# A change to a kernel

A Trainium2 kernel in raw Bass. Each change is traced through the code before it is run; then its result is given, and at the end why.

## The inputs

From the reference program:

~~~python
D_MODEL = 1024
BATCH = 1
SEQ = 1024
DEPTH = 1
DEC_BATCH = 8
DEC_SEQ = 1
PAST_LEN = 8192
PAGE_SIZE = 128
H_MLSTM = 4
DK_MLSTM = D_MODEL // 8
DV_MLSTM = D_MODEL // 8
W_MLSTM = H_MLSTM * DV_MLSTM
H_RET = 4
DK_RET = D_MODEL // 8
DV_RET = D_MODEL // 8
W_RET = H_RET * DV_RET
MIX_WIDTH = W_MLSTM + W_RET
CHUNK = 128
ROPE_BASE = 10000.0
EPS = 1e-6
PEER_HEADS = 8
PEER_NKEYS = 128
PEER_EXPERTS = PEER_NKEYS * PEER_NKEYS
PEER_QDIM = 256
PEER_HALF = PEER_QDIM // 2
PEER_TOPK = 16
PEER_BLOCK = 128
OFF_MQ = 0
OFF_MK = OFF_MQ + H_MLSTM * DK_MLSTM
OFF_MV = OFF_MK + H_MLSTM * DK_MLSTM
OFF_MO = OFF_MV + W_MLSTM
OFF_MI = OFF_MO + W_MLSTM
OFF_MF = OFF_MI + H_MLSTM
OFF_RQ = OFF_MF + H_MLSTM
OFF_RK = OFF_RQ + H_RET * DK_RET
OFF_RV = OFF_RK + H_RET * DK_RET
OFF_RG = OFF_RV + W_RET
PROJ_WIDTH = OFF_RG + W_RET
kernel_name = 'hymba_mlstm_retention_peer_step'
_drawn_inputs = setup_inputs
def setup_inputs(seed: int = 0) -> dict:
    key = jax.random.key(seed)
    ks = jax.random.split(key, 20)
    nrm = jax.random.normal
    f32 = jnp.float32
    return {
        'x_prompt': nrm(ks[0], (BATCH, SEQ, D_MODEL), f32),
        'x_sample': nrm(ks[1], (DEC_BATCH, DEC_SEQ, D_MODEL), f32),
        'state_mlstm_C': 0.1 * nrm(ks[2], (DEPTH, DEC_BATCH, H_MLSTM, DK_MLSTM, DV_MLSTM), f32),
        'state_mlstm_n': 0.1 * nrm(ks[3], (DEPTH, DEC_BATCH, H_MLSTM, DK_MLSTM), f32),
        'state_mlstm_m': nrm(ks[4], (DEPTH, DEC_BATCH, H_MLSTM), f32),
        'state_ret_S': nrm(ks[5], (DEPTH, DEC_BATCH, H_RET, DK_RET, DV_RET), f32),
        'pos_sample': jnp.full((DEC_BATCH,), PAST_LEN, dtype=jnp.int32),
        'rms_mix_g': 1.0 + 0.02 * nrm(ks[6], (DEPTH, D_MODEL), f32),
        'w_in': nrm(ks[7], (DEPTH, D_MODEL, PROJ_WIDTH), f32) * D_MODEL ** -0.5,
        'b_igate': 0.1 * nrm(ks[8], (DEPTH, H_MLSTM), f32),
        'b_fgate': jnp.linspace(3.0, 6.0, H_MLSTM, dtype=f32)[None, :] + 0.01 * nrm(ks[9], (DEPTH, H_MLSTM), f32),
        'norm_mlstm_g': 1.0 + 0.02 * nrm(ks[10], (DEPTH, W_MLSTM), f32),
        'norm_ret_g': 1.0 + 0.02 * nrm(ks[11], (DEPTH, W_RET), f32),
        'w_out': nrm(ks[12], (DEPTH, MIX_WIDTH, D_MODEL), f32) * MIX_WIDTH ** -0.5,
        'rms_ffn_g': 1.0 + 0.02 * nrm(ks[13], (DEPTH, D_MODEL), f32),
        'w_query': nrm(ks[14], (DEPTH, D_MODEL, PEER_HEADS * PEER_QDIM), f32) * D_MODEL ** -0.5,
        'sub_keys': nrm(ks[15], (DEPTH, PEER_HEADS, 2, PEER_NKEYS, PEER_HALF), f32) * PEER_HALF ** -0.5,
        'peer_u': nrm(ks[16], (DEPTH, PEER_EXPERTS, D_MODEL), f32) * D_MODEL ** -0.5,
        'peer_v': nrm(ks[17], (DEPTH, PEER_EXPERTS, D_MODEL), f32) * PEER_HEADS ** -0.5,
        'rms_final_g': 1.0 + 0.02 * nrm(ks[18], (D_MODEL,), f32),
    }
def setup_inputs(seed=0):
    import zlib
    import numpy as np
    out = dict(_drawn_inputs(seed))
    spreads = {}
    factors = {'norm_mlstm_g': 37.76, 'norm_ret_g': 35.83, 'rms_final_g': 23.774, 'rms_ffn_g': 16.07}
    for name, (base, spread) in spreads.items():
        noise = np.random.default_rng([zlib.crc32(name.encode()), seed]).standard_normal(out[name].shape)
        drawn = base * np.exp(spread * noise) if base else spread * noise
        out[name] = __import__('jax').numpy.asarray(drawn.astype(out[name].dtype))
    for name, factor in factors.items():
        out[name] = (out[name] * factor).astype(out[name].dtype)
    return out
~~~

## The kernel

This version passes the check below. Parts that the changes do not touch are left out, as marked.

~~~python
from contextlib import ExitStack
import numpy as np
import concourse.bass as bass
from concourse import mybir
F32 = mybir.dt.float32
F32R = mybir.dt.float32r
U32 = mybir.dt.uint32
BF16 = mybir.dt.bfloat16
I32 = mybir.dt.int32
ALU = mybir.AluOpType
ACT = mybir.ActivationFunctionType
AX = mybir.AxisListType
P = 128
D = 1024
ND = D // P
SEQ = 1024
NC = SEQ // P
NS = 8
T = SEQ + NS
NT = NC + 1
H = 4
EPS = 1e-6
SCALE = float(P) ** -0.5
PH, NK, TOPK = 8, 128, 16
GROUPS = [range(0, 4), range(4, NC), range(NC, NT)]
SUB = 64
DENSE = 768
TG = DENSE // P
GT = NC - TG
NG = GT * P
NU = NG + NS
NV1 = 16
TL = TG // 2
CH = DENSE // 2
NSUB = DENSE // SUB
# ... lines 36 to 41 left out
LOW = -3.0e38
# ... lines 43 to 48 stand in the diff
    def __init__(self, eng, sem, start=0):
        self.eng, self.sem, self.n, self.start = eng, sem, 0, start
        self.loop, self.per = None, 0
# ... lines 52 to 66 left out
    def mark(self, ins):
        ins.then_inc(self.sem, 1)
        self.n += 1
# ... lines 70 to 75 stand in the diff
            return ctx.enter_context(nc.sbuf_tensor(name, shape, dt, side=side))
        def ps(ctx, name, shape=(P, 512), dt=F32):
            return ctx.enter_context(nc.psum_tensor(name, list(shape), dt))
        held = {}
        live = [top.enter_context(ExitStack())]
        def sem(name):
# ... lines 82 to 127 stand in the diff
        hx = sb(st, "hx", [P, P + 1])
# ... lines 129 to 156 left out
        wifh, wifl = (sb(st, "wif_" + x, [P, ND, 2 * H], F32R) for x in ("hi", "lo"))
# ... lines 158 to 168 left out
        pb = ps(st, "pb", (P, 1024))
        pp = [ps(st, f"pp{i}") for i in range(2)]
        pt, pS, pA, pU = (ps(st, f"p{i}") for i in "tSAU")
        names = ("xn xt hi lo ss0 sq ms root0 rstd0 gain_in ident_in whi wlo w_free pj_done pj_out tr_done tr_out "
                 "rot_done s_done sd_done ka_done a_done h_done u_done c_done kb_done up_done cs_done hs_done "
                 "heads_done root_done var_done preset ang_done sin_done chain bc_done arg_done dm_done "
                 "gain_w wif_hi wif_lo pre_done pre_out z_done e1_done e2_done rows_done cols_ps cols_out dec_ps "
                 "exp_out out_c out_m gate_in ret_in ml_in cs_in out_cs").split()
        S = {n: sem("h_" + n) for n in names}
        x_in = [sem(f"h_x_in{t}") for t in range(NT)]
        w_in = [sem(f"h_w_in{i}") for i in range(RAW)]
        TC = T // 3
# ... lines 181 to 186 stand in the diff
            return H + hd if hd < H else hd - H
        @block.sync
        def _(sp):
# ... lines 190 to 207 left out
            for kb in range(RAW, 2 * ND):
                sp.wait_ge(S["wlo"], kb - RAW + 1)
                w_load(kb)
                if kb == ND:
# ... lines 212 to 214 left out
                    sp.dma_start(neg[:, :], A["neg"]).then_inc(S["ml_in"], 16)
                    sp.dma_start(selneg[:, :, :], A["selneg"]).then_inc(S["ml_in"], 16)
# ... lines 217 to 222 stand in the diff
                h, W, src = hd % H, (P if hd < H else P + 1), A["csr" if hd < H else "csm"]
                nc.gpsimd.dma_start(cs[:, :, 0:W], src[:, h]).then_inc(S["cs_in"], 16)
# ... lines 225 to 243 left out
        def _(pe):
# ... lines 245 to 255 left out
            def project(m, blocks):
# ... lines 257 to 264 left out
                tok, dst = slice(t * P, t * P + r), pp[m % 2][:r, :]
                for k in blocks:
                    if i == 0:
# ... lines 268 to 274 stand in the diff
                        last.then_inc(S["w_free"], 1)
# ... lines 276 to 289 left out
            def gate_inputs(c):
# ... lines 291 to 296 left out
                for g in range(2):
# ... lines 298 to 304 stand in the diff
                pe.wait_ge(S["rows_done"], 1)
# ... lines 306 to 377 left out
        def _(act):
# ... lines 379 to 422 left out
            for m in range(NTILE):
# ... lines 424 to 471 left out
                else:
                    if hd:
                        act.wait_ge(S["hs_done"], hd)
                    else:
# ... lines 476 to 481 stand in the diff
            v = nc.vector
            ch = Chain(dve, S["chain"])
# ... lines 484 to 488 left out
            def x_low(m):
                if m >= NT:
                    return
# ... lines 492 to 499 stand in the diff
# ... lines 500 to 505 left out
                v.tensor_scalar(ss[:, s], ss[:, s], 1.0 / D, EPS, ALU.mult, ALU.add).then_inc(S["ms"], 1)
# ... lines 507 to 649 left out
            for n in range(NTILE):
# ... lines 651 to 661 left out
                if t < NC:
# ... lines 663 to 701 left out
# ... lines 702 to 707 stand in the diff
                        if hd >= 2:
                            dve.wait_ge(S["out_c"], 16 * (hd - 1))
# ... lines 710 to 745 left out
# ... lines 746 to 776 stand in the diff
                sp.wait_ge(x2_done, 2 * t + 2)
                sp.dma_start(x2_dram[t * P:t * P + r, :], x2[:r, t % 2, :]).then_inc(x2_saved[t % 2], 16)
                sp.wait_ge(hn_done, t + 1)
                if t >= TG:
                    sp.dma_start(hs_dram[(t - TG) * P:(t - TG) * P + r, :], mix[:r, t, :]).then_inc(hs_out, 16)
                if t + 2 < NT:
# ... lines 783 to 788 stand in the diff
        @block.tensor
        def _(pe):
            mm, tp = nc.tensor.matmul, nc.tensor.transpose
# ... lines 792 to 800 left out
            def out(t):
                r = rows(t)
                pe.wait_ge(ml_done, t + 1)
                for n in range(2):
                    u = 2 * t + n
# ... lines 806 to 818 stand in the diff
# ... lines 819 to 833 left out
        def _(act):
            ac = nc.scalar.activation
# ... lines 836 to 844 left out
            def h_high(t):
                r = rows(t)
                act.wait_ge(h_done, t + 1)
# ... lines 848 to 856 stand in the diff
# ... lines 857 to 859 left out
                ac(mix[:r, t, :], x2[:r, t % 2, :], ACT.Square, accum_out=ss[:r, t:t + 1]).then_inc(sq_done, 1)
                act.wait_ge(ms_done, t + 1)
# ... lines 862 to 867 stand in the diff
# ... lines 868 to 875 left out
            def h_low(t):
# ... lines 877 to 879 left out
                v.tensor_tensor(hn_lo[:, :, s], ph[:, :].rearrange("p (k n) -> p k n", k=ND)[:, :, 0:r],
# ... lines 881 to 890 stand in the diff
# ... lines 891 to 902 left out
                v.scalar_tensor_tensor(mix[:r, t, :], x2[:r, t % 2, :], rstd[:r, t:t + 1], gr[:r, :], ALU.mult,
                                       ALU.mult).then_inc(hn_done, 1)
# ... lines 905 to 916 stand in the diff
    gate_tok = sb(own, "gate_tok", [P, NG])
    pu = [ps(own, f"u_p{g}") for g in range(2)]
    u_in, a_out = ([sem(f"{x}{i}") for i in range(2)] for x in ("u_in", "a_out"))
    uhi_done, ulo_done, up_done, gelu_done, iota_in = (
        sem(n) for n in ("uhi_done", "ulo_done", "up_done", "gelu_done", "iota_in"))
    def u_load(sp, e, s, first=False):
# ... lines 923 to 936 left out
    def u_unit(pe, e, s, g):
        mm = nc.tensor.matmul
# ... lines 939 to 949 left out
    def u_gelu(act, e, s, g, half):
        act.wait_ge(up_done, 2 * e + g + 1)
# ... lines 952 to 957 stand in the diff
        posn = sb(both, "posn", [P, NT, PH, TOPK], U32)
        picks = sb(both, "picks", [PH * NS, 4, TOPK], U32)
# ... lines 960 to 968 stand in the diff
            cand = sb(st, "cand", [P, 4, TOPK * TOPK])
            crest = sb(st, "crest", [P, 4, TOPK * TOPK])
            qs = sb(st, "qs", [P, 2, PH, PH * NS])
# ... lines 972 to 987 stand in the diff
                        sp.wait_ge(wqlo_done, h + 1)
                        sp.dma_start(wq[:, :, :], A["w_query"][h + 1]).then_inc(wq_in, 16)
# ... lines 990 to 1002 left out
            def _(pe):
# ... lines 1004 to 1052 left out
            def _(act):
                def query_high(h):
                    act.wait_ge(wq_in, 16 * h + 16)
# ... lines 1056 to 1062 stand in the diff
                    for c in range(3):
# ... lines 1064 to 1086 left out
            def _(dve):
# ... lines 1088 to 1092 left out
                def query_low(h):
                    dve.wait_ge(wqhi_done, h + 1)
# ... lines 1095 to 1101 stand in the diff
# ... lines 1102 to 1155 left out
                v.tensor_copy(spare[:, :], zero1[:, :]).then_inc(picks_done, 1)
# ... lines 1157 to 1172 stand in the diff
            E0 = E_TOPK
# ... lines 1174 to 1177 left out
            def _(sp):
                for e in range(E0, E0 + E_DECODE):
                    u_load(sp, e + 2, e % 2)
                    a_store(sp, e, e % 2)
            @block.tensor
            def _(pe):
# ... lines 1184 to 1224 left out
            def _(dve):
# ... lines 1226 to 1244 left out
                for i, t in enumerate(ORDER):
# ... lines 1246 to 1262 left out
                    if i >= PET:
                        dve.wait_ge(oh_done, i + 1)
# ... lines 1265 to 1295 stand in the diff
            with pe.Fori(0, NSUB // 2) as j:
                for s in range(2):
                    for n in range(NSTEP):
                        i, b = (2 * j + s) * NSTEP + n, n % 2
                        pe.wait_ge(hot1, i + 1)
                        pe.wait_ge(hot2, i + 2)
                        for k in range(STEP):
                            if k % HALF == 0:
                                pe.wait_ge(bank_out, 2 * i + k // HALF + 1)
                            last = nc.tensor.matmul(pg[2 * b + k // HALF][:, (k % HALF) * NK:(k % HALF + 1) * NK],
                                                    one2[:, b, k, :], one1[:, b, k, :], start=True, stop=True)
                            if k == HALF - 1:
                                last.then_inc(bank_full, 1)
                        last.then_inc(step_done, 1)
                        if n % 2:
                            u_unit(pe, G0 + 4 * j + 2 * s + n // 4, n // 4, n // 2 % 2)
# ... lines 1312 to 1317 stand in the diff
                    for n in range(NSTEP):
                        i, b = (2 * j + s) * NSTEP + n, n % 2
                        for c in range(2):
                            if c == 0:
                                act.wait_ge(bank_full, i + 1)
# ... lines 1323 to 1329 stand in the diff
                            p, half = n // 4, G0 // 2 + 2 * j + s
                            e = G0 + 4 * j + 2 * s + p
# ... lines 1332 to 1337 stand in the diff
            dve.sem_inc(hot2, 1)
            dve.wait_ge(iota_in, 16)
            io = iota[:, :].unsqueeze(1).broadcast_to([P, STEP, NK])
            with dve.Fori(0, NSUB // 2) as j:
                for s in range(2):
                    for n in range(NSTEP):
# ... lines 1344 to 1351 left out
                        v.tensor_tensor(one2[:, b], raw[:, :, :], col[2], ALU.mult).then_inc(hot2, 1)
                        if n % 4 == 3:
# ... lines 1354 to 1360 stand in the diff
        dots = sb(st, "s_dots", [P, NU])
        wd = sb(st, "s_wd", [P, NS, NS])
        py = [ps(st, f"s_y{i}") for i in range(2)]
# ... lines 1364 to 1378 left out
        def _(pool):
            pool.wait_ge(idx_done, 1)
            for n in range(NU):
# ... lines 1382 to 1387 stand in the diff
            for n in range(NS):
                pool.wait_ge(dot_done, NU - RING + n + 1)
                gather(NU + n, A["peer_v"], NG + n)
            for n in range(NV1):
                if n < RING:
                    pool.wait_ge(y_done, 1)
                else:
                    pool.wait_ge(add_done, n - RING + 1)
                gather(NU + NS + n, A["peer_v"], n)
        @block.sync
        def _(sp):
            sp.dma_start(hr[:, :, :], hs_dram[0:NG, :].rearrange("(t p) d -> p t d", p=P)).then_inc(hr_in, 16)
            def two(j):
                for p in range(2):
                    u_load(sp, 2 * j + p + 2, p)
                    a_store(sp, 2 * j + p, p)
            two(J0)
            sp.dma_start(ys[:, :], x2_dram[SEQ:T, :]).then_inc(x_in, 16)
# ... lines 1406 to 1415 stand in the diff
                for p in range(2):
                    for g in range(2):
                        u_unit(pe, 2 * j + p, p, g)
            with pe.Fori(J0, JG + 1) as j:
                pair(j)
            pe.wait_ge(wd_done, 1)
            for n in range(NS):
                pe.wait_ge(row_in[n], 16 * (NU // RING + 1))
                for i in range(2):
                    last = nc.tensor.matmul(py[i][:NS, :], wd[:, n, :], ring[:, n, i * 512:(i + 1) * 512],
                                            start=(n == 0), stop=(n == NS - 1))
            last.then_inc(y_done, 1)
            with pe.Fori(JG + 1, J1) as j:
                pair(j)
        @block.scalar
        def _(act):
            def pair(j, more=True):
                for p in range(2):
                    for g in range(2):
                        u_gelu(act, 2 * j + p, p, g, j)
                    if more:
                        u_high(act, 2 * j + p + 2, p, j + 1)
            with act.Fori(J0, JG) as j:
                pair(j)
            act.wait_ge(dot_done, NU)
            nc.scalar.activation(dots[:, :], dots[:, :], ACT.Gelu).then_inc(act_done, 1)
            with act.Fori(JG, J1 - 1) as j:
                pair(j)
            pair(J1 - 1, more=False)
        @block.vector
        def _(dve):
# ... lines 1447 to 1493 left out
            dve.wait_ge(y_done, 1)
            dve.wait_ge(x_in, 16)
# ... lines 1496 to 1502 stand in the diff
    SLOTS = 4
    NQ = NP // SLOTS
# ... lines 1505 to 1513 stand in the diff
        y = sb(st, "y_rows", [P, 2, TL, D])
        gf = sb(st, "g_final", [P, D])
        junk = sb(st, "y_junk", [P, D])
# ... lines 1517 to 1523 stand in the diff
                sem("y_" + n) for n in ("x_in", "gf_in", "ones", "wf", "whi", "wlo", "vhi", "vlo", "mm", "ev", "sq",
                                        "ms", "root", "rstd", "done", "out", "add"))
        FINISH = [[*range(TL), TL, TL + 1], [TL, *range(TL)]]
        def row_of(g, i):
            if i < TL:
                return y[:, g, i, :]
            return ys[:, :] if i > TL else yt[:, g, :]
# ... lines 1531 to 1547 stand in the diff
            for n in range(NG - NV1):
                if n >= RING:
                    pool.wait_ge(add_done, n - RING + 1)
                nc.gpsimd.indirect_dma_start(
                    out=ring[:, n % RING, :], out_offset=None, in_=A["peer_v"],
                    in_offset=bass.IndirectOffsetOnAxis(ap=idx[:, NV1 + n:NV1 + n + 1], axis=0)
# ... lines 1554 to 1561 stand in the diff
            for g in range(2):
                sp.dma_start(y[:, g], x2_dram[g * N:(g + 1) * N, :].rearrange("(t p) d -> p t d", p=P)).then_inc(x_in, 16)
# ... lines 1564 to 1605 left out
        def _(act):
# ... lines 1607 to 1617 stand in the diff
                for r in range(SLOTS):
# ... lines 1619 to 1647 left out
        def _(dve):
            v = nc.vector
# ... lines 1650 to 1667 stand in the diff
                v.tensor_tensor(wl[:, s], wf[:, :, :], wh[:, s].bitcast(F32), ALU.subtract).then_inc(wlo_done, 1)
# ... lines 1669 to 1735 left out
    idx = np.arange(P)[:, None]
# ... lines 1737 to 1788 left out
OUTPUTS = {"y": (T, D), "cm": (H, P, P + 1), "csm": (H, P, NS, P + 1), "m": (H, 1 + NS), "cr": (H, P, P), "csr": (H, P, NS, P)}
# ... lines 1790 to 1795 left out
    A = {k[3:]: nc.dram_tensor(k, v.shape, mybir.dt.from_np(v.dtype), kind="ExternalInput").ap()
         for k, v in arrays.items()}
    O = {k: nc.dram_tensor(f"out_{k}", s, F32, kind="ExternalOutput").ap() for k, s in OUTPUTS.items()}
# ... lines 1799 to 1805 left out
~~~

## The check

Each version is built for the chip and then run in the instruction-level simulator with its race detector on. The run must end, and the outputs must be finite and agree with the reference within bounds. A version can fail by a data race, a semaphore race, a deadlock, NaN or inf, wrong values, a read of memory that it has not written, or a refusal by the build. The simulator fills memory that was never written with NaN and refuses most reads of bytes that still belong to an earlier tile. The race detector takes semaphore waits and drains, with what follows from them, as order. Queue order serves between TensorE's matmuls and transposes, except in the row-tile case below; on another engine it does not order a compute instruction's write after an earlier compute instruction's read, whatever the distance. It also counts as data races, when nothing orders them, two engines on one PSUM bank and 32-partition quadrant, reads included; two matmuls from different row tiles of one tiling mode into one bank and quadrant; and two Pool instructions in which different Q7 cores both read or both write the same 16 partitions, the cores being counted from each operand's start partition. A wait on an engine's compute instruction covers its earlier compute instructions. Most reads of SBUF or PSUM bytes last written under another tensor's name are refused, padding included.

## Change 1, to the kernel above

~~~diff
--- before.py
+++ after.py
@@ -43,6 +43,7 @@
 PROJ = 3 * P + 8
 K0, V0 = P, 2 * P
 NEG = -1.0e30
+SLOT = 2 * D + 4 * TL * P
 def rows(t):
     return P if t < NC else NS
 class Chain:
@@ -70,6 +71,29 @@
         return self.n
     def wait(self, n):
         self.eng.wait_ge(self.sem, self.value(n))
+class Query:
+    def __init__(self, late, late_r, keep):
+        self.raw = late[:, 0:2048].rearrange("p (k d) -> p k d", k=ND)
+        self.hi, self.lo = (late_r[:, n * 2048:(n + 1) * 2048].rearrange("p (k d) -> p k d", k=ND)
+                            for n in (1, 2))
+        self.keys = late[:, 6144:8192].rearrange("p (h s n) -> p h s n", s=2, n=NK)
+        self.wq_in, self.hi_done, self.lo_done, self.sk_in = (
+            keep(n) for n in ("wq_in", "wqhi_done", "wqlo_done", "sk_in"))
+class Pair:
+    def __init__(self, sem, s, raw):
+        N = TL * P
+        self.v = raw[:, 0:2 * D].rearrange("p (e d) -> p e d", d=D)
+        self.a = raw[:, 2 * D:2 * D + 2 * N].rearrange("p (e t) -> p e t", t=N)
+        self.g = raw[:, 2 * D + 2 * N:SLOT].rearrange("p (c e t) -> p c e t", e=2, t=SUB)
+        self.v_in, self.a_in, self.g_in = (sem(f"{x}{s}") for x in ("v_in", "a_in", "g_in"))
+    def load(self, sp, A, a_dram, g_dram, g, j):
+        N = TL * P
+        SG = N // SUB
+        sp.dma_start(self.v[:, :, :], A["peer_v"][bass.ds(j * 2 * P, 2 * P), :].rearrange("(e p) d -> p e d", p=P)
+                     ).then_inc(self.v_in, 16)
+        sp.dma_start(self.a[:, :, :], a_dram[bass.ds(2 * j, 2), :, g * N:(g + 1) * N].rearrange("e p t -> p e t")
+                     ).then_inc(self.a_in, 16)
+        sp.dma_start(self.g[:, :, :, :], g_dram[j, :, g * SG:(g + 1) * SG]).then_inc(self.g_in, 16)
 def build(nc, A, O):
     with ExitStack() as top:
         def sb(ctx, name, shape, dt=F32, side=None):
@@ -82,46 +106,65 @@
             if name not in held:
                 held[name] = live[0].enter_context(nc.semaphore(name))
             return held[name]
-        def retire():
-            clear("")
-            live[0].close()
+        def twin(ctx, name, shape):
+            with nc.sbuf_tensor(name + "_r", shape, F32R) as rounded:
+                pass
+            return rounded, sb(ctx, name, shape)
+        def keep(name):
+            return top.enter_context(nc.semaphore(name))
+        def expire():
+            old = list(held.values()), live[0]
             held.clear()
             live[0] = top.enter_context(ExitStack())
-        def clear(prefix):
-            with nc.Block() as block:
-                @block.vector
-                def _(dve):
-                    for name in held:
-                        if name.startswith(prefix):
-                            dve.sem_clear(held[name])
+            return old
         x2_dram = nc.dram_tensor("x2_scratch", (T, D), F32, kind="Internal").ap()
         hs_dram = nc.dram_tensor("hn_rows_scratch", (NG + NS, D), F32, kind="Internal").ap()
         g_dram = nc.dram_tensor("gate_scratch", (NK // 2, NK, NSUB, 2, SUB), F32, kind="Internal").ap()
         a_dram = nc.dram_tensor("act_scratch", (NK, P, DENSE), F32, kind="Internal").ap()
         picks_dram = nc.dram_tensor("picks_scratch", (PH * NS, 4, TOPK), U32, kind="Internal").ap()
         ident = sb(top, "ident", [P, P])
+        late_r, late = twin(top, "late", [P, NK * SUB])
+        first_query = Query(late, late_r, keep)
         with ExitStack() as up:
             with ExitStack() as mixer:
-                hn = mixer_stages(nc, A, O, mixer, up, sb, ps, sem, ident, x2_dram, hs_dram)
-            retire()
+                hn = mixer_stages(nc, A, O, mixer, up, sb, ps, sem, keep, expire, ident, x2_dram, hs_dram, twin, late_r, first_query)
+            old = expire()
             ys = sb(top, "ys", [NS, D])
             yt = sb(top, "yt", [P, GT, D])
             idx = sb(top, "row_idx", [P, NU], U32)
             wt = sb(top, "row_weight", [P, NG])
-            up_phase(nc, A, up, sb, ps, sem, ident, hn, x2_dram, hs_dram, g_dram, a_dram, ys, yt, idx, wt, picks_dram)
-        down_phase(nc, A, O, top, sb, ps, sem, x2_dram, g_dram, a_dram, ys, yt, idx, wt)
+            av = sb(top, "act_tile", [P, 2, DENSE])
+            up_phase(nc, A, up, sb, ps, sem, ident, hn, x2_dram, hs_dram, g_dram, a_dram, ys, yt, idx, wt, av, late, picks_dram,
+                     first_query, old)
+        down_phase(nc, A, O, top, sb, ps, sem, x2_dram, g_dram, a_dram, ys, yt, idx, wt, late)
 TOK = [0, 1, 2, 3, NC, 4, 5, 6, 7]
 NH = 2 * H
 NTILE = NH * NT
 RAW = 4
-def mixer_stages(nc, A, O, own, up, sb, ps, sem, ident, x2_dram, hs_dram):
+WO = [3, 4, 5, 6, 7, 0, 1, 2]
+def mixer_stages(nc, A, O, own, up, sb, ps, sem, keep, expire, ident, x2_dram, hs_dram, twin, late, first_query):
     mix = sb(own, "mix", [P, NT, D])
     gain = sb(own, "gain", [P, 4, ND])
     gmix, gnm = gain[:, 0, :], gain[:, 1, :]
+    xh = sb(own, "xn_hi", [P, ND, T], F32R)
+    xla, wo_a = twin(own, "xn_lo_a", [P, 3, T])
+    wh, wl = (late[:, n * 4096:(n + 1) * 4096].rearrange("p (k d) -> p k d", k=ND) for n in range(2))
+    wo_in, wohi_done, wolo_done = (keep("wo_" + n) for n in ("in", "hi", "lo"))
+    def wo_parts(k, wo_b):
+        raw = wo_a[:, k, 0:D] if k < 3 else wo_b[:, k - 3, 0:D]
+        return raw, xh[:, k, 0:D], late[:, k * D:(k + 1) * D]
+    def wo_high(act, j, wo_b=None):
+        raw, hi, lo = wo_parts(WO[j], wo_b)
+        act.wait_ge(wo_in, 16 * (j + 1))
+        nc.scalar.activation(hi, raw, ACT.Copy, scale=gnm[:, WO[j]:WO[j] + 1]).then_inc(wohi_done, 1)
+    def wo_low(dve, j, wo_b=None):
+        raw, hi, lo = wo_parts(WO[j], wo_b)
+        dve.wait_ge(wohi_done, j + 1)
+        nc.vector.scalar_tensor_tensor(lo, raw, gnm[:, WO[j]:WO[j] + 1], hi.bitcast(F32), ALU.mult,
+                                       ALU.subtract).then_inc(wolo_done, 1)
     with ExitStack() as st, nc.Block() as block:
-        xh, xl = (sb(st, "xn_" + x, [P, ND, T], F32R) for x in ("hi", "lo"))
+        xlb, wo_b = twin(st, "xn_lo_b", [P, 5, T])
         wr = sb(st, "wp_raw", [P, RAW, 512])
-        wh, wl = (sb(st, "wp_" + x, [P, ND, 512], F32R) for x in ("hi", "lo"))
         pr = sb(st, "pr", [P, 3, PROJ])
         gate = sb(st, "gate", [P, 2, NT, P])
         hh = sb(st, "h", [P, NT, P])
@@ -181,6 +224,8 @@
         def of(n):
             hd, i = divmod(n, NT)
             return hd, i, TOK[i], rows(TOK[i]), hd < H, hd % H
+        def xl(k):
+            return xla[:, k, :] if k < 3 else xlb[:, k - 3, :]
         def prompt(n):
             return NC * (n // NT) + TOK[n % NT]
         def w_index(hd):
@@ -217,6 +262,9 @@
             for kb in range(2 * ND, NH * ND):
                 sp.wait_ge(S["wlo"], kb - RAW + 1)
                 w_load(kb)
+            sp.wait_ge(S["pj_done"], NTILE)
+            for k in WO:
+                sp.dma_start(wo_parts(k, wo_b)[0], A["w_out"][:, k, :]).then_inc(wo_in, 16)
         @block.gpsimd
         def _(pool):
             def cs_load(hd):
@@ -268,7 +316,7 @@
                         pe.wait_ge(S["wlo"], ND * hd + k + 1)
                     mm(dst, xh[:, k, tok], wh[:, k, :], start=(k == 0), stop=False)
                     mm(dst, xh[:, k, tok], wl[:, k, :], start=False, stop=False)
-                    last = mm(dst, xl[:, k, tok], wh[:, k, :], start=False, stop=(k == ND - 1))
+                    last = mm(dst, xl(k)[:, tok], wh[:, k, :], start=False, stop=(k == ND - 1))
                     if k == ND - 1:
                         last.then_inc(S["pj_done"], 1)
                     elif i == NT - 1:
@@ -298,7 +346,7 @@
                     dst, w4 = pb[:H, g * 512:g * 512 + TC], slice(g * H, (g + 1) * H)
                     for k in range(ND):
                         mm(dst, wifh[:, k, w4], xh[:, k, s], start=(k == 0), stop=False)
-                        mm(dst, wifh[:, k, w4], xl[:, k, s], start=False, stop=False)
+                        mm(dst, wifh[:, k, w4], xl(k)[:, s], start=False, stop=False)
                         last = mm(dst, wifl[:, k, w4], xh[:, k, s], start=False, stop=(k == ND - 1))
                 last.then_inc(S["pre_done"], 1)
             def gate_columns():
@@ -476,6 +524,8 @@
                         act.wait_ge(S["preset"], 1)
                     ac(qm[:, :, :].rearrange("p a b -> p (a b)")[:, 0:NS * NS:NS + 1], pt[:, 0:NS],
                        ACT.Copy).then_inc(S["tr_out"], 1)
+            for j in range(5):
+                wo_high(act, j, wo_b)
             head_root(NH - 1)
         @block.vector
         def _(dve):
@@ -492,8 +542,10 @@
                 t, r = TOK[m], rows(TOK[m])
                 dve.wait_ge(S["hi"], m + 1)
                 s = slice(t * P, t * P + r)
-                v.tensor_tensor(xl[:, :, s], pb[:, :].rearrange("p (k n) -> p k n", k=ND)[:, :, 0:r],
-                                xh[:, :, s].bitcast(F32), ALU.subtract).then_inc(S["lo"], 1)
+                pk = pb[:, :].rearrange("p (k n) -> p k n", k=ND)
+                v.tensor_tensor(xla[:, :, s], pk[:, 0:3, 0:r], xh[:, 0:3, s].bitcast(F32), ALU.subtract)
+                v.tensor_tensor(xlb[:, :, s], pk[:, 3:ND, 0:r], xh[:, 3:ND, s].bitcast(F32),
+                                ALU.subtract).then_inc(S["lo"], 1)
             def w_low(hd, k):
                 if hd >= NH:
                     return
@@ -702,6 +754,8 @@
                     if i == NT - 3:
                         for k in range(4):
                             w_low(hd + 1, k)
+                    if n == NTILE - 1:
+                        wo_low(dve, 0, wo_b)
                     dve.wait_ge(S["a_done"], p + 1)
                     dve.wait_ge(S["u_done"], p + 1)
                     if t == 0:
@@ -746,31 +800,32 @@
                 if i == NT - 1:
                     ch.wait(ch.n)
                     v.tensor_scalar(mv[:, :, 1], mv[:, :, 1], EPS, None, ALU.add).then_inc(S["var_done"], 1)
+            wo_low(dve, 1, wo_b)
             finish(NH - 1)
+            for j in range(2, 5):
+                wo_low(dve, j, wo_b)
+    old = expire()
     hn_hi, hn_lo = (sb(up, "hn_" + x, [P, ND, T], F32R, side="right") for x in ("hi", "lo"))
     with ExitStack() as st, nc.Block() as block:
-        wo = sb(st, "wo_raw", [P, 2, D])
-        woh, wol = (sb(st, "wo_" + x, [P, ND, D], F32R) for x in ("hi", "lo"))
         x2 = sb(st, "x2", [P, 2, D])
         mh, ml = (sb(st, "mixT_" + x, [P, 2, ND, P], F32R) for x in ("hi", "lo"))
         gr = sb(st, "g_ffn", [P, D])
         ss, rstd = (sb(st, x, [P, NT]) for x in ("ss2", "rstd2"))
         pm, ph = ps(st, "o_m", (P, 1024)), ps(st, "o_h", (P, 1024))
         py = [ps(st, f"o_y{i}") for i in range(4)]
-        wo_in, x_in, x2_saved = ([sem(f"o_{x}{i}") for i in range(2)] for x in ("wo_in", "x_in", "x2_saved"))
-        gr_in, ones_set, wohi_done, wolo_done, mt_done, mh_done, ml_done, y_done, x2_done, sq_done, ms_done, \
+        x_in, x2_saved = ([sem(f"o_{x}{i}") for i in range(2)] for x in ("x_in", "x2_saved"))
+        gr_in, ones_set, mt_done, mh_done, ml_done, y_done, x2_done, sq_done, ms_done, \
             root_done, rstd_done, hn_done, h_done, h_hi, h_lo, hs_out = (
-                sem("o_" + n) for n in ("gr_in", "ones", "wohi", "wolo", "mt", "mh", "ml", "y", "x2", "sq", "ms",
+                sem("o_" + n) for n in ("gr_in", "ones", "mt", "mh", "ml", "y", "x2", "sq", "ms",
                                         "root", "rstd", "hn", "h", "hhi", "hlo", "hs_out"))
+        @block.gpsimd
+        def _(pool):
+            for s in old[0]:
+                pool.sem_clear(s)
         @block.sync
         def _(sp):
-            for k in range(2):
-                sp.dma_start(wo[:, k, :], A["w_out"][:, k, :]).then_inc(wo_in[k], 16)
             for t in range(2):
                 sp.dma_start(x2[:, t, :], A["x"][t * P:(t + 1) * P, :]).then_inc(x_in[t], 16)
-            for k in range(2, ND):
-                sp.wait_ge(wolo_done, k - 1)
-                sp.dma_start(wo[:, k % 2, :], A["w_out"][:, k, :]).then_inc(wo_in[k % 2], 16)
             sp.dma_start(gr[:, :], A["g_ffn"]).then_inc(gr_in, 16)
             for t in range(NT):
                 r = rows(t)
@@ -783,6 +838,10 @@
                     r = rows(t + 2)
                     sp.wait_ge(x2_saved[t % 2], 16 * (t // 2 + 1))
                     sp.dma_start(x2[:r, t % 2, :], A["x"][(t + 2) * P:(t + 2) * P + r, :]).then_inc(x_in[t % 2], 16)
+                if t == NT - 2:
+                    sp.wait_ge(y_done, 2 * NT)
+                    sp.dma_start(first_query.raw, A["w_query"][0]).then_inc(first_query.wq_in, 16)
+                    sp.dma_start(first_query.keys, A["sub_keys"]).then_inc(first_query.sk_in, 16)
             sp.wait_ge(x2_saved[0], 16 * (NT - NT // 2))
             sp.wait_ge(x2_saved[1], 16 * (NT // 2))
             sp.wait_ge(hs_out, 16 * (NT - TG))
@@ -806,13 +865,15 @@
                     if u >= 4:
                         pe.wait_ge(x2_done, u - 3)
                     d = slice(n * 512, (n + 1) * 512)
-                    for k in range(ND):
+                    for j, k in enumerate(WO):
                         if u == 0:
-                            pe.wait_ge(wolo_done, k + 1)
+                            pe.wait_ge(wolo_done, j + 1)
                         dst = py[u % 4][:r, :]
-                        mm(dst, mh[:, t % 2, k, 0:r], woh[:, k, d], start=(k == 0), stop=False)
-                        mm(dst, mh[:, t % 2, k, 0:r], wol[:, k, d], start=False, stop=False)
-                        last = mm(dst, ml[:, t % 2, k, 0:r], woh[:, k, d], start=False, stop=(k == ND - 1))
+                        raw, hi, lo = wo_parts(k, None) if k < 3 else (None, xh[:, k, 0:D],
+                                                                       late[:, k * D:(k + 1) * D])
+                        mm(dst, mh[:, t % 2, k, 0:r], hi[:, d], start=(j == 0), stop=False)
+                        mm(dst, mh[:, t % 2, k, 0:r], lo[:, d], start=False, stop=False)
+                        last = mm(dst, ml[:, t % 2, k, 0:r], hi[:, d], start=False, stop=(j == ND - 1))
                     last.then_inc(y_done, 1)
             def h_turn(t):
                 r = rows(t)
@@ -848,9 +909,8 @@
                 ac(hn_hi[:, :, t * P:t * P + r], ph[:, :].rearrange("p (k n) -> p k n", k=ND)[:, :, 0:r],
                    ACT.Copy).then_inc(h_hi, 1)
             m_high(0)
-            for k in range(ND):
-                act.wait_ge(wo_in[k % 2], 16 * (k // 2 + 1))
-                ac(woh[:, k, :], wo[:, k % 2, :], ACT.Copy, scale=gnm[:, k:k + 1]).then_inc(wohi_done, 1)
+            for j in range(5, ND):
+                wo_high(act, j)
             m_high(1)
             act.wait_ge(ones_set, 1)
             for t in range(NT):
@@ -862,6 +922,8 @@
                 ac(rstd[:, t:t + 1], ss[:, t:t + 1], ACT.Sqrt).then_inc(root_done, 1)
                 if t:
                     h_high(t - 1)
+            act.wait_ge(first_query.wq_in, 16)
+            ac(first_query.hi, first_query.raw, ACT.Copy).then_inc(first_query.hi_done, 1)
             h_high(NT - 1)
         @block.vector
         def _(dve):
@@ -881,10 +943,8 @@
                                 hn_hi[:, :, s].bitcast(F32), ALU.subtract).then_inc(h_lo, 1)
             v.memset(ss[:, :], 1.0).then_inc(ones_set, 1)
             m_low(0)
-            for k in range(ND):
-                dve.wait_ge(wohi_done, k + 1)
-                v.scalar_tensor_tensor(wol[:, k, :], wo[:, k % 2, :], gnm[:, k:k + 1], woh[:, k, :].bitcast(F32),
-                                       ALU.mult, ALU.subtract).then_inc(wolo_done, 1)
+            for j in range(5, ND):
+                wo_low(dve, j)
             m_low(1)
             dve.wait_ge(gr_in, 16)
             for t in range(NT):
@@ -905,12 +965,15 @@
                 if t:
                     h_low(t - 1)
             h_low(NT - 1)
+            dve.wait_ge(first_query.hi_done, 1)
+            v.tensor_tensor(first_query.lo, first_query.raw, first_query.hi.bitcast(F32),
+                            ALU.subtract).then_inc(first_query.lo_done, 1)
+    old[1].close()
     return hn_hi, hn_lo
-def up_phase(nc, A, own, sb, ps, sem, ident, hn, x2_dram, hs_dram, g_dram, a_dram, ys, yt, idx, wt, picks_dram):
+def up_phase(nc, A, own, sb, ps, sem, ident, hn, x2_dram, hs_dram, g_dram, a_dram, ys, yt, idx, wt, av, late, picks_dram, first_query, old):
     hn_hi, hn_lo = hn
     u_raw = sb(own, "u_raw", [P, 2, ND, P])
     uh, ul = (sb(own, "u_" + x, [P, 2, ND, P], F32R) for x in ("hi", "lo"))
-    av = sb(own, "act_tile", [P, 2, DENSE])
     iota = sb(own, "iota", [P, NK])
     e3T = sb(own, "e3T", [P, 3, DENSE + NS])
     e_tok = sb(own, "e_tok", [P, GT, 2, NK])
@@ -952,6 +1015,7 @@
         if g == 0 and not (isinstance(e, int) and e < 2):
             act.wait_ge(a_out[s], 16 * half)
         nc.scalar.activation(av[:, s, g * CH:(g + 1) * CH], pu[g][:, 0:CH], ACT.Gelu).then_inc(gelu_done, 1)
+    saved = [sem(f"g_saved{i}") for i in range(2)]
     with ExitStack() as both:
         ti = sb(both, "ti", [P, NT, 2, PH, TOPK], U32)
         tops = sb(both, "tops", [P, NT, PH, TOPK])
@@ -960,9 +1024,7 @@
         turned = sb(both, "picks_turned", [NS, PH, 4, TOPK], U32)
         picks_done, picks_io = (sem(n) for n in ("picks_done", "picks_io"))
         with ExitStack() as st, nc.Block() as block:
-            wq = sb(st, "wq", [P, ND, 2 * P])
-            wqh, wql = (sb(st, "wq_" + x, [P, ND, 2 * P], F32R) for x in ("hi", "lo"))
-            sk = sb(st, "sk", [P, PH, 2, NK])
+            wq, wqh, wql, sk = first_query.raw, first_query.hi, first_query.lo, first_query.keys
             qT = sb(st, "qT", [P, 2, T])
             tv = sb(st, "tv", [P, 4, 2, TOPK])
             rest = sb(st, "rest", [P, 4, 2, NK])
@@ -972,16 +1034,19 @@
             spare, carrier, zero1 = (sb(st, "spare" + x, [P, 1]) for x in "abc")
             pq = [ps(st, f"s_q{i}") for i in range(2)]
             pscore = [ps(st, f"s_s{i}", (P, 4, 2, NK)) for i in range(2)]
-            wq_in, wqhi_done, wqlo_done, sk_in, q_done, q_out, score_done, score_used, chain = (
-                sem(n) for n in ("wq_in", "wqhi_done", "wqlo_done", "sk_in", "q_done", "q_out", "score_done",
-                                 "score_used", "s_chain"))
+            wq_in, wqhi_done, wqlo_done, sk_in = (
+                first_query.wq_in, first_query.hi_done, first_query.lo_done, first_query.sk_in)
+            q_done, q_out, score_done, score_used, chain = (
+                sem(n) for n in ("q_done", "q_out", "score_done", "score_used", "s_chain"))
             TC = T // 3
+            @block.gpsimd
+            def _(pool):
+                for s in old[0]:
+                    pool.sem_clear(s)
             @block.sync
             def _(sp):
-                sp.dma_start(wq[:, :, :], A["w_query"][0]).then_inc(wq_in, 16)
                 for e in range(2):
                     u_load(sp, e, e, first=True)
-                sp.dma_start(sk[:, :, :, :], A["sub_keys"]).then_inc(sk_in, 16)
                 sp.dma_start(iota[:, :], A["iota"]).then_inc(iota_in, 16)
                 for h in range(PH):
                     if h + 1 < PH:
@@ -1056,7 +1121,6 @@
                     if h:
                         act.wait_ge(q_done, 6 * h)
                     nc.scalar.activation(wqh[:, :, :], wq[:, :, :], ACT.Copy).then_inc(wqhi_done, 1)
-                query_high(0)
                 for e in range(2):
                     u_high(act, e, e, 0)
                 for h in range(PH):
@@ -1095,7 +1159,6 @@
                     v.tensor_tensor(wql[:, :, :], wq[:, :, :], wqh[:, :, :].bitcast(F32),
                                     ALU.subtract).then_inc(wqlo_done, 1)
                 ch.mark(v.memset(qs[:, :, :, :], 0.0))
-                query_low(0)
                 u_low(dve, 0, 0)
                 ch.mark(v.memset(zero1[:, :], 0.0))
                 ch.mark(v.memset(ti[:, NC].rearrange("p i h k -> p (i h k)"), 0))
@@ -1157,16 +1220,19 @@
                 for e in range(2 * PH + 2, E_TOPK + 1):
                     u_low(dve, e, e % 2)
                 ch.wait(ch.n)
+        old[1].close()
         with ExitStack() as st, nc.Block() as block:
             K8 = PH * TOPK
             ident_b = sb(st, "d_ident", [P, P], BF16)
-            i1 = sb(st, "d_i1", [P, NT, 2, PH, TOPK])
+            i1, ab, gt, se = (late[:, at:at + n] for at, n in ((0, 2 * NT * K8), (2 * NT * K8, 2 * NT * K8),
+                                                               (4 * NT * K8, NT * K8), (5 * NT * K8, NT * K8)))
+            i1 = i1.rearrange("p (t i h k) -> p t i h k", i=2, h=PH, k=TOPK)
+            ab = ab.rearrange("p (t i k) -> p t i k", i=2, k=K8)
+            gt = gt.rearrange("p (t k) -> p t k", k=K8)
+            se = se.rearrange("p (t h k) -> p t h k", h=PH, k=TOPK)
             ab_u = sb(st, "d_abu", [P, NT, 2, K8], U32)
-            ab = sb(st, "d_ab", [P, NT, 2, K8])
             oh = sb(st, "d_oh", [P, 2, TOPK, 2, K8], BF16)
-            se = sb(st, "d_se", [P, NT, PH, TOPK])
             sm = sb(st, "d_sum", [P, NT * PH, 2])
-            gt = sb(st, "d_gate", [P, NT, K8])
             pt = [ps(st, f"d_t{i}") for i in range(2)]
             diff_done, exp_done, ident_done, oh_done, gt_done, t_done, t_out, chain = (
                 sem(n) for n in ("d_diff", "d_exp", "d_ident", "d_oh_done", "d_gtdone", "d_tdone", "d_tout", "d_chain"))
@@ -1265,31 +1331,25 @@
                         v.tensor_reduce(e_tok[:, t - TG, :, :], oh[:, b].rearrange("p j i k -> p i k j"), AX.X, ALU.add)
                         v.tensor_copy(gate_tok[:, (t - TG) * NK:(t - TG + 1) * NK], gt[:, t, :])
                     u_low(dve, E0 + i + 2, i % 2)
+    g_late = late[:, :].rearrange("p (a b) -> p a b", b=SUB)
     with ExitStack() as st, nc.Block() as block:
         HALF = STEP // 2
         NSTEP = SUB // STEP
         one1, one2 = (sb(st, f"one{i}", [P, 2, STEP, NK]) for i in (1, 2))
         raw = sb(st, "raw", [P, STEP, NK])
-        gbuf = sb(st, "gbuf", [P, 2, NK, SUB])
+        gbuf = [sb(st, "gbuf", [P, NK, SUB]), g_late]
         pg = [ps(st, f"g_p{i}") for i in range(4)]
         hot1, raw_done, hot2, step_done, bank_full, bank_out = (
             sem(n) for n in ("g_hot1", "g_raw", "g_hot2", "g_step", "g_full", "g_bank_out"))
-        saved = [sem(f"g_saved{i}") for i in range(2)]
         @block.sync
         def _(sp):
-            for s in range(2):
-                sp.sem_inc(saved[s], 16)
             with sp.Fori(0, NSUB // 2) as j:
                 for s in range(2):
                     for p in range(2):
                         e = G0 + 4 * j + 2 * s + p
                         u_load(sp, e + 2, p)
                         a_store(sp, e, p)
-                    sp.wait_ge(bank_out, (2 * NSTEP) * (2 * j + s + 1) + 4)
-                    sp.dma_start(g_dram[:, :, 2 * j + s].rearrange("q i e t -> i q e t"),
-                                 gbuf[:, s, :, :].rearrange("i (q e) t -> i q e t", e=2)).then_inc(saved[s], 16)
-            for s in range(2):
-                sp.wait_ge(saved[s], 16 * (NSUB // 2) + 16)
+            sp.wait_ge(saved[0], 16 * (NSUB // 2) + 16)
         @block.tensor
         def _(pe):
             pe.sem_inc(step_done, 2)
@@ -1312,6 +1372,8 @@
         @block.scalar
         def _(act):
             act.sem_inc(bank_out, 4)
+            for s in range(2):
+                act.sem_inc(saved[s], 16)
             with act.Fori(0, NSUB // 2) as j:
                 for s in range(2):
                     act.wait_ge(saved[s], 16 * j + 16)
@@ -1323,7 +1385,7 @@
                             else:
                                 act.wait_ge(step_done, i + 3)
                             t = n * STEP + c * HALF
-                            nc.scalar.activation(gbuf[:, s, :, t:t + HALF],
+                            nc.scalar.activation(gbuf[s][:, :, t:t + HALF],
                                                  pg[2 * b + c][:, :].rearrange("p (t i) -> p i t", t=HALF),
                                                  ACT.Copy).then_inc(bank_out, 1)
                         if n % 2:
@@ -1332,6 +1394,9 @@
                             u_gelu(act, e, p, n // 2 % 2, half)
                             if n // 2 % 2:
                                 u_high(act, e + 2, p, half + 1)
+                    act.wait_ge(bank_out, (2 * NSTEP) * (2 * j + s + 1) + 4)
+                    nc.scalar.dma_start(g_dram[:, :, 2 * j + s].rearrange("q i e t -> i q e t"),
+                                 gbuf[s][:, :, :].rearrange("i (q e) t -> i q e t", e=2)).then_inc(saved[s], 16)
         @block.vector
         def _(dve):
             v = nc.vector
@@ -1354,7 +1419,7 @@
                             u_low(dve, G0 + 4 * j + 2 * s + n // 4 + 1, (n // 4 + 1) % 2)
     with ExitStack() as st, nc.Block() as block:
         ring = sb(st, "s_ring", [P, RING, D])
-        hb = sb(st, "s_hb", [P, NS, D])
+        hb = g_late[:, :, :].rearrange("p a b -> p (a b)").rearrange("p (n d) -> p n d", d=D)
         hr = sb(st, "s_hr", [P, GT, D])
         idx_f = sb(st, "s_idxf", [P, NU])
         junk = sb(st, "s_junk", [P, D])
@@ -1382,6 +1447,8 @@
                 if n >= RING:
                     pool.wait_ge(dot_done, n - RING + 1)
                 gather(n, A["peer_u"], n)
+                if n == 15:
+                    pool.wait_ge(saved[1], 16 * (NSUB // 2) + 16)
                 if n % 16 == 15 and n // 16 < NS:
                     i = NG + n // 16
                     nc.gpsimd.dma_start(hb[:, n // 16, :], hs_dram[i:i + 1, :].broadcast_to([P, D])).then_inc(h_in, 16)
@@ -1406,10 +1473,11 @@
             sp.dma_start(yt[:, :, :], x2_dram[DENSE:SEQ, :].rearrange("(t p) d -> p t d", p=P)).then_inc(xt_in, 16)
             with sp.Fori(J0 + 1, J1 - 1) as j:
                 two(j)
+            sp.wait_ge(dot_done, NU)
+            for s in range(2):
+                Pair(sem, s, late[:, s * SLOT:(s + 1) * SLOT]).load(sp, A, a_dram, g_dram, 0, s)
             for p in range(2):
                 a_store(sp, NK - 2 + p, p)
-            for p in range(2):
-                sp.wait_ge(a_out[p], 16 * (NK // 2))
         @block.tensor
         def _(pe):
             def pair(j):
@@ -1496,7 +1564,7 @@
             for i in range(2):
                 v.tensor_tensor(ys[:, i * 512:(i + 1) * 512], py[i][:NS, :], ys[:, i * 512:(i + 1) * 512],
                                 ALU.add).then_inc(y_out, 1)
-def down_phase(nc, A, O, own, sb, ps, sem, x2_dram, g_dram, a_dram, ys, yt, idx, wt):
+def down_phase(nc, A, O, own, sb, ps, sem, x2_dram, g_dram, a_dram, ys, yt, idx, wt, late):
     N = TL * P
     SG = N // SUB
     NP = NK // 2
@@ -1505,9 +1573,9 @@
     QA = (NG - NV1) // RING
     QT = (NK - NV1) // RING
     with ExitStack() as st, nc.Block() as block:
-        v_raw = sb(st, "v_raw", [P, SLOTS, 2, D])
-        a_raw = sb(st, "a_raw", [P, SLOTS, 2, N])
-        g_raw = sb(st, "g_raw", [P, SLOTS, SG, 2, SUB])
+        raw = sb(st, "down_raw", [P, (SLOTS - 2) * SLOT])
+        slot = [Pair(sem, s, (late, raw)[s // 2][:, s % 2 * SLOT:(s % 2 + 1) * SLOT]) for s in range(SLOTS)]
+        a_out = [sem(f"a_out{i}") for i in range(2)]
         wf = sb(st, "wf", [P, 2, N])
         wh, wl = (sb(st, "w_" + x, [P, 2, 2, N], F32R) for x in ("hi", "lo"))
         vh, vl = (sb(st, "v_" + x, [P, 2, 2, D], F32R) for x in ("hi", "lo"))
@@ -1517,7 +1585,6 @@
         ring = sb(st, "y_ring", [P, RING, D])
         ss, rstd = (sb(st, x, [P, 2, TL + 2]) for x in ("y_ss", "y_rstd"))
         py = [[ps(st, f"y_p{t}{i}") for i in range(2)] for t in range(TL)]
-        v_in, a_in, g_in = ([sem(f"{x}{i}") for i in range(SLOTS)] for x in ("v_in", "a_in", "g_in"))
         row_in = [sem(f"y_row_in{i}") for i in range(RING)]
         x_in, gf_in, ones_set, wf_done, whi_done, wlo_done, vhi_done, vlo_done, mm_done, ev_done, sq_done, ms_done, \
             root_done, rstd_done, y_done, y_out, add_done = (
@@ -1531,17 +1598,11 @@
         def out_rows(g, i):
             t = TL * g + i if i < TL else NC if i > TL else TG + g
             return slice(t * P, t * P + rows(t))
-        def load(sp, g, j, s):
-            sp.dma_start(v_raw[:, s], A["peer_v"][bass.ds(j * 2 * P, 2 * P), :].rearrange("(e p) d -> p e d", p=P)
-                         ).then_inc(v_in[s], 16)
-            sp.dma_start(a_raw[:, s], a_dram[bass.ds(2 * j, 2), :, g * N:(g + 1) * N].rearrange("e p t -> p e t")
-                         ).then_inc(a_in[s], 16)
-            sp.dma_start(g_raw[:, s], g_dram[j, :, g * SG:(g + 1) * SG]).then_inc(g_in[s], 16)
         def reload(sp, g, j, s):
             n = NP * g + j
             sp.wait_ge(vlo_done, 2 * (n - SLOTS) + 2)
             sp.wait_ge(wf_done, 2 * (n - SLOTS) + 2)
-            load(sp, g, j, s)
+            slot[s].load(sp, A, a_dram, g_dram, g, j)
         @block.gpsimd
         def _(pool):
             pool.wait_ge(vhi_done, 1)
@@ -1554,8 +1615,10 @@
                 ).then_inc(row_in[n % RING], 16)
         @block.sync
         def _(sp):
-            for s in range(SLOTS):
-                load(sp, 0, s, s)
+            for s in range(2, SLOTS):
+                slot[s].load(sp, A, a_dram, g_dram, 0, s)
+            for p in range(2):
+                sp.wait_ge(a_out[p], 16 * (NK // 2))
             with sp.Fori(1, NQ) as q:
                 for s in range(SLOTS):
                     reload(sp, 0, SLOTS * q + s, s)
@@ -1607,11 +1670,11 @@
             ac = nc.scalar.activation
             def pair(n, r, q, fresh=False):
                 s = r % 2
-                act.wait_ge(v_in[r], 16 * q + 16)
+                act.wait_ge(slot[r].v_in, 16 * q + 16)
                 if not (fresh and r < 2):
                     act.wait_ge(mm_done, n - 1)
                 for e in range(2):
-                    ac(vh[:, s, e, :], v_raw[:, r, e, :], ACT.Copy).then_inc(vhi_done, 1)
+                    ac(vh[:, s, e, :], slot[r].v[:, e, :], ACT.Copy).then_inc(vhi_done, 1)
                 act.wait_ge(wf_done, 2 * n + 2)
                 ac(wh[:, s], wf[:, :, :], ACT.Copy).then_inc(whi_done, 1)
             def four(q, fresh=False):
@@ -1650,18 +1713,18 @@
             v.memset(ss[:, :, :], 1.0).then_inc(ones_set, 1)
             def pair(n, r, q, fresh=False):
                 s = r % 2
-                dve.wait_ge(a_in[r], 16 * q + 16)
-                dve.wait_ge(g_in[r], 16 * q + 16)
+                dve.wait_ge(slot[r].a_in, 16 * q + 16)
+                dve.wait_ge(slot[r].g_in, 16 * q + 16)
                 if not (fresh and r == 0):
                     dve.wait_ge(whi_done, n)
                     dve.wait_ge(wlo_done, n)
                 for e in range(2):
                     v.tensor_tensor(wf[:, e, :].rearrange("p (c t) -> p c t", c=SG),
-                                    a_raw[:, r, e, :].rearrange("p (c t) -> p c t", c=SG), g_raw[:, r, :, e, :],
+                                    slot[r].a[:, e, :].rearrange("p (c t) -> p c t", c=SG), slot[r].g[:, :, e, :],
                                     ALU.mult).then_inc(wf_done, 1)
                 for e in range(2):
                     dve.wait_ge(vhi_done, 2 * n + e + 1)
-                    v.tensor_tensor(vl[:, s, e, :], v_raw[:, r, e, :], vh[:, s, e, :].bitcast(F32),
+                    v.tensor_tensor(vl[:, s, e, :], slot[r].v[:, e, :], vh[:, s, e, :].bitcast(F32),
                                     ALU.subtract).then_inc(vlo_done, 1)
                 dve.wait_ge(whi_done, n + 1)
                 dve.wait_ge(wf_done, 2 * n + 2)
~~~

### Trace

1. Hunks in order.
- `SLOT`, `Query`, `Pair`: views of larger tensors; `SLOT` = 2*1024 + 4*3*128 = 3584 columns.
- `twin`, `keep`, `expire` replace `retire`/`clear`; `late`/`late_r` and `av` go to `top`.
- Mixer: `xh` moves to `own`, `xl` splits into `xla`/`xlb`, `wh`/`wl` sit in `late_r`; `WO` and semaphores `wo_in`, `wohi_done`, `wolo_done` are new.
- Sync: after `pj_done`, eight `w_out` DMAs on `wo_in`. ACT and DVE convert five blocks early.
- Output block: the `wo` tiles go; blocks j = 5..7 remain; `first_query` is prefetched; old semaphores are cleared on Pool.
- Up phase: wq, sk, i1, ab, gt, se, half of `gbuf`, and `hb` use `late`; the gate store moves to ACT.
- Down phase: slots 0 and 1 use `late` and are loaded in the block before.

2. Space, output block, in bytes: `mix` 36864, `gain` 128, `xn_hi` 33024, `xn_lo_a` 12384, `late` 32768, `ident` 512, `x2` 8192, `mh`/`ml` 16384, `gr` 4096, `ss`/`rstd` 72, `hn_hi`/`hn_lo` 66048. The sum is 210472 against about 208 KiB. It fits by about 2,300. In the mixer block, 32768 of `wh`/`wl` is exchanged for the 32768 of `late`, and the xl total is unchanged.

3. Up phase: standing tensors come to 157312 (hn 66048, u_raw 8192, uh/ul 16384, av 6144, iota 512, e3T 9312, e_tok 2048, gate_tok 1024, ys 4096, yt 8192, idx 1056, wt 1024, ident 512, late 32768). The gate block indexes a 512-column bank as `(k % HALF) * NK`, which suggests STEP 8: 16384 + 4096 + 32768 more gives 210560. One half of `gbuf` moved out exactly as `late` moved in, so this block does not grow. Down: two slots are 7168 columns, within the 8192 of `late`.

4. Are names consistent under `twin`? `xla` is written as `xn_lo_a_r` and read so by the matmuls; `wo_a` is written by DMA as `xn_lo_a` and read so by ACT and DVE. In `Query`, raw and keys are always `late`, hi and lo always `late_r`. The wo low parts are `late_r` for DVE and PE alike. `i1`, `ab`, `gt`, `se`, `gbuf[1]`, `hb` and slots 0, 1 are `late`, each filled anew. No printed read crosses a name.

5. May the `w_out` loads overwrite xl? `sp.wait_ge(S["pj_done"], NTILE)`, with NTILE = 8*9 = 72, covers all earlier PE reads; TensorE matmuls complete in program order. `xh`, `wh` and `wl` are written only after `wo_in`, so after that wait too. Whether `gate_inputs` is issued before the last projection lies in lines left out.

6. Now the loads themselves: `for k in WO: sp.dma_start(wo_parts(k, wo_b)[0], A["w_out"][:, k, :]).then_inc(wo_in, 16)`. No wait stands between the trips. First trip k = 3, second k = 4, last k = 2. Eight DMAs can be in flight together, all adding 16 to the single `wo_in`.

7. The reader is `act.wait_ge(wo_in, 16 * (j + 1))`. Trip j = 0 waits for 16 and reads `wo_b[:, 0, 0:D]`; j = 1 waits for 32; j = 4 waits for 80; j = 7 waits for 128. Does 16 mean that the DMA of k = 3 has landed? The DMA page of the Trainium skill states that the 16 engines finish independently, each posting +1, and that with two DMAs in flight on one semaphore a wait for 16*(k+1) can pass before DMA k has fully landed. Here ten engines could have finished k = 3 while six increments come from k = 4. The value is 16 and ACT reads six engines' partitions too early.

8. Could another order save it? Sharing the SP queue does not: the same skill page says completion is not FIFO per issuing engine. A throttle is also missing: the SP does not wait for `wohi_done` or `wolo_done` between issues. The removed code did have both: `wo_in[k]` was two semaphores, and `sp.wait_ge(wolo_done, k - 1)` left at most one DMA in flight on each. Only the last wait, 128 at j = 7, is met by all increments and nothing else. The waits at 16 through 112 are open to increments of different DMAs. This is a semaphore race, met near the end of the first block.

9. DVE behind it: `dve.wait_ge(wohi_done, j + 1)` is one increment per ACT instruction, so ACT order carries it, and raw is read with the same flaw inherited. `wo_low(dve, 0, wo_b)` stands inside the last DVE trip, before `a_done`, while ACT issues `wo_high` after its loop. Would ACT's last trip need a later DVE result? The ACT loop lines are largely left out, so this stays unsettled.

10. Prefetch of the first query: at t = 7, SP waits `y_done` for 18, that is, all `out` trips. x for t = 8 was loaded at t = 6, and u = 17 needs `x2_done` only at 14, so SP holds nothing that PE needs. `late` is then free of wo lows. `wq_in` and `sk_in` have one DMA each, and ACT waits 16: sound.

11. Gate stores: ACT waits `bank_out` for 16*(2j+s+1)+4 (NSTEP = 8), which covers its own copies, then issues the DMA. Before rewriting `gbuf[s]`, it waits `saved[s]` at 16*j+16. With the initial 16, that means j stores have landed; one per semaphore is in flight. The last `saved[1]`, 16*6+16 = 112, is awaited by Pool before the first `hb` write. This closes.

12. Down slots 0 and 1: SP issues them after `dot_done` reaches NU, so `hb` has been read. `v_in0`, `a_in0`, `g_in0` each have one DMA; the later reloads wait `vlo_done` and `wf_done`. `a_out` is now awaited in the down block under the same name. `expire` keeps old semaphores allocated until a block has cleared them on Pool, and closes their stack after that block. Nothing further is found.

13. Weighing: space and names hold as far as printed, and the riskier reuse of `late` by `hb` is ordered by `saved[1]`. The certain fault is `wo_in`: eight unordered DMAs on one semaphore with partial waits, present on every schedule as a structure. Step 7 also yields an unordered read of `wo_b`, but its cause is that the wait can be met by different increments, so the forecast is a semaphore race at the first `wo_high`.

Verdict before the run: it fails with a semaphore race (chance of passing: 8 in 100).

### Result

The version failed with a semaphore race.

~~~text
SemaphoreRace: Activation (I-4273) waits for semaphore $104 wo_in >= 16, which can be met by SP (I-203) (incremented it to 16) and also by SP (I-210) (incremented it to 128): on hardware the wait may pass after either.
~~~

## Trying a fix

Steps 6 to 8 found this. I-203 and I-210 are the first and eighth `w_out` DMAs from SP; the wait of I-4273 for 16 is `wo_high` at j = 0. Each block needs its own count: eight semaphores supply it while the loads still overlap.

~~~diff
--- before.py
+++ after.py
@@ -150,5 +150,6 @@
     xla, wo_a = twin(own, "xn_lo_a", [P, 3, T])
     wh, wl = (late[:, n * 4096:(n + 1) * 4096].rearrange("p (k d) -> p k d", k=ND) for n in range(2))
-    wo_in, wohi_done, wolo_done = (keep("wo_" + n) for n in ("in", "hi", "lo"))
+    wo_in = [keep(f"wo_in{j}") for j in range(ND)]
+    wohi_done, wolo_done = (keep("wo_" + n) for n in ("hi", "lo"))
     def wo_parts(k, wo_b):
         raw = wo_a[:, k, 0:D] if k < 3 else wo_b[:, k - 3, 0:D]
@@ -156,5 +157,5 @@
     def wo_high(act, j, wo_b=None):
         raw, hi, lo = wo_parts(WO[j], wo_b)
-        act.wait_ge(wo_in, 16 * (j + 1))
+        act.wait_ge(wo_in[j], 16)
         nc.scalar.activation(hi, raw, ACT.Copy, scale=gnm[:, WO[j]:WO[j] + 1]).then_inc(wohi_done, 1)
     def wo_low(dve, j, wo_b=None):
@@ -264,6 +265,6 @@
                 w_load(kb)
             sp.wait_ge(S["pj_done"], NTILE)
-            for k in WO:
-                sp.dma_start(wo_parts(k, wo_b)[0], A["w_out"][:, k, :]).then_inc(wo_in, 16)
+            for j, k in enumerate(WO):
+                sp.dma_start(wo_parts(k, wo_b)[0], A["w_out"][:, k, :]).then_inc(wo_in[j], 16)
         @block.gpsimd
         def _(pool):
~~~

Each `wo_in[j]` receives one DMA, so 16 can only mean that block j has landed, for ACT and through `wohi_done` for DVE. Seven more semaphores are held to the end; the printed lists suggest about 107 at the peak in the output block, likely within what remains. No tensor grows. The main risk is a fault hidden so far: the early `wo_low` in DVE's last trip rests on left-out ACT lines, and the reuse of `late` has not yet run. Chance of passing: 77 in 100.

The patched version stopped with an error in the simulator.

~~~text
RuntimeError: Attempt to update semaphore #173 g_in2 but it's being used by a software dma
~~~

### A second try, on top of the first

The run shows the first fault gone; another now shows. SP updates #173, `g_in2`, a number the simulator ties to a software DMA. #104 was `wo_in`; after the first patch `wo_in`, hi and lo fill 104 to 113, so `S` likely starts at 114. `out_cs`, entry 59 of `names` counted from 0, then gets 173, with `cs_in` at 172. Printed code loads `cs_in` with `nc.gpsimd.dma_start`; `out_cs` likely belongs to a Pool store. `expire` and `old[1].close()` return these numbers for reuse, after a clear that evidently does not end the tie. The first patch likely shifted `out_cs` from 166 to 173, and the release of such numbers set this off. The repair withholds such numbers: `keep` holds the mixer's nine DMA semaphores in `S`, since left-out lines hide which others Pool uses.

~~~diff
--- before.py
+++ after.py
@@ -219,5 +219,5 @@
                  "gain_w wif_hi wif_lo pre_done pre_out z_done e1_done e2_done rows_done cols_ps cols_out dec_ps "
                  "exp_out out_c out_m gate_in ret_in ml_in cs_in out_cs").split()
-        S = {n: sem("h_" + n) for n in names}
+        S = {n: (keep if n.endswith("_in") or n.startswith("out_") else sem)("h_" + n) for n in names}
         x_in = [sem(f"h_x_in{t}") for t in range(NT)]
         w_in = [sem(f"h_w_in{i}") for i in range(RAW)]
~~~

The nine semaphores ending in `_in` or starting with `out_` stay allocated, so `g_in2` and the other `Pair` semaphores can no longer take a number that `cs_in` or `out_cs` used. The peak in the output block is unchanged; later blocks hold nine more, likely within the limit. Kept names leave `old[0]` and are not cleared, and nothing later reads them. The risks are another Pool DMA semaphore outside `S` and a later fault in the down phase, not yet run. Chance of passing: 70 in 100.

The patched version passed the check.

The run confirms both patches together (not run on a chip): separate counts for the `w_out` loads, and kept numbers that later HWDGE loads cannot take. It cures both messages and adds no wait; the eight loads still overlap. It gives up nine semaphore numbers, perhaps more than needed, as the choice by name rests on left-out lines. No other printed place needs mending.

## Why change 1 failed

The rule that decides the first fault is in the message and in the Trainium skill's page on DMA: up to 16 engines finish independently, so a partial count over several loads in flight does not show that the first has landed. Before the change, two semaphores and the wait on `wolo_done` before each later issue protected these loads.

The second run shows another rule: the simulator refuses an HWDGE update of a semaphore number still tied to a software DMA. Closing the stack of semaphores returns such a number for reuse, so a number still tied to a software DMA should not go to a semaphore that an HWDGE load updates. That `out_cs` was the earlier owner is likely, by a count that rests on left-out lines; that keeping nine semaphores ended the error agrees with it, though it also changed which numbers later semaphores get. Whether a clash of this kind stood in change 1 before the first patch was not run. The runs do not show whether a chip would meet this second fault. `retire` also cleared and reused numbers, and the printed code does not show why that version met no such clash.

A chip could give wrong values from the first fault: the same page reports stale partitions on trn2, and here `wo_high` could convert bytes still holding `xla` or `xlb` data.

The trace in hindsight. The forecast of the result was right, and steps 6 to 8 decided it.

The trace missed a second fault. Step 12 followed `expire` to the closing of its stack and found nothing further, but did not ask which kind of DMA had used the numbers that are then given out again. The second run stopped there, at `g_in2`.

Steps 5 and 9 rested partly on left-out lines; steps 3 and 11 on an inferred STEP of 8. The patched version keeps the lines of steps 9 and 11, and those of step 5 but for the semaphore of each load, so its pass clears them under this check. Step 12 did not test whether every DMA increment is ordered before the Pool clears of `old[0]`. The patch also takes nine semaphores out of that list.

To carry over. When a change issues several DMAs back to back on one semaphore, check that no consumer waits for a partial count; each load consumed separately needs its own semaphore, or a wait before the next issue. When a change frees semaphores for reuse, check also which kind of DMA used each number, and do not let a number still tied to a software DMA pass to a semaphore that another kind of DMA updates; keeping it allocated is one way.
